# A change to a kernel

A Trainium2 kernel in raw Bass. Each change is traced through the code before it is run; then its result is given, and at the end why.

## The inputs

From the reference program:

~~~python
D_MODEL = 1024
BATCH = 1
SEQ = 256
DEPTH = 2
GRID_W = 64
N_MEM = 256
HEAD_DIM = 64
NORM_EPS = 1e-6
MEM_HEADS = 4
MEM_DIM = MEM_HEADS * HEAD_DIM
MIX_DIM = D_MODEL - MEM_DIM
NA_HEADS = MIX_DIM // HEAD_DIM
NA_WIN_H = 8
NA_WIN_W = 16
NA_QBLK_W = 16
NA_KBLK_W = NA_QBLK_W + NA_WIN_W
NA_IN = 3 * MIX_DIM + MEM_DIM
GLA_HEADS = 4
GLA_DK = MIX_DIM // 2 // GLA_HEADS
GLA_DV = MIX_DIM // GLA_HEADS
GLA_GATE_RANK = 16
GLA_TAU = 16.0
GLA_CHUNK = 64
GLA_IN = 2 * GLA_HEADS * GLA_DK + 2 * MIX_DIM + 2 * GLA_GATE_RANK + MEM_DIM
N_GROUPS = 4
EXPERTS_PER_GROUP = 8
N_EXPERTS = N_GROUPS * EXPERTS_PER_GROUP
TOP_K = 2
EXPERT_FF = 512
MOE_BLOCK = 256
N_NA_LAYERS = (DEPTH + 1) // 2
N_GLA_LAYERS = DEPTH // 2
kernel_name = "hybrid_na_gla_hmoe_encoder"
_drawn_inputs = setup_inputs
def setup_inputs(seed: int = 0) -> dict:
    key = jax.random.key(seed)
    ks = jax.random.split(key, 21)
    nrm = lambda k, shape, s: jax.random.normal(k, shape, jnp.float32) * s
    D = D_MODEL
    return {
        "x": nrm(ks[0], (BATCH, SEQ, D), 1.0),
        "mem": nrm(ks[1], (BATCH, N_MEM, D), 1.0),
        "mem_norm": 1.0 + nrm(ks[2], (D,), 0.02),
        "final_norm": 1.0 + nrm(ks[3], (D,), 0.02),
        "norm_mix": 1.0 + nrm(ks[4], (DEPTH, D), 0.02),
        "norm_ffn": 1.0 + nrm(ks[5], (DEPTH, D), 0.02),
        "w_mem_kv": nrm(ks[6], (DEPTH, D, 2 * MEM_DIM), D ** -0.5),
        "w_out": nrm(ks[7], (DEPTH, D, D), D ** -0.5),
        "na_w_in": nrm(ks[8], (N_NA_LAYERS, D, NA_IN), D ** -0.5),
        "na_rpb": nrm(ks[9], (N_NA_LAYERS, NA_HEADS, 2 * NA_WIN_H - 1, 2 * NA_WIN_W - 1), 0.1),
        "gla_w_in": nrm(ks[10], (N_GLA_LAYERS, D, GLA_IN), D ** -0.5),
        "gla_gate_up": nrm(ks[11], (N_GLA_LAYERS, 2, GLA_GATE_RANK, GLA_HEADS * GLA_DK), GLA_GATE_RANK ** -0.5),
        "gla_gate_bias": nrm(ks[12], (N_GLA_LAYERS, 2, GLA_HEADS * GLA_DK), 0.1),
        "gla_out_norm": 1.0 + nrm(ks[13], (N_GLA_LAYERS, GLA_DV), 0.02),
        "moe_w_group": nrm(ks[14], (DEPTH, D, N_GROUPS), D ** -0.5),
        "moe_b_group": nrm(ks[15], (DEPTH, N_GROUPS), 0.01),
        "moe_w_router": nrm(ks[16], (DEPTH, D, N_EXPERTS), D ** -0.5),
        "moe_b_router": nrm(ks[17], (DEPTH, N_EXPERTS), 0.01),
        "moe_w1": nrm(ks[18], (DEPTH, N_EXPERTS, D, EXPERT_FF), D ** -0.5),
        "moe_w3": nrm(ks[19], (DEPTH, N_EXPERTS, D, EXPERT_FF), D ** -0.5),
        "moe_w2": nrm(ks[20], (DEPTH, N_EXPERTS, EXPERT_FF, D), EXPERT_FF ** -0.5),
    }
def setup_inputs(seed=0):
    import zlib
    import numpy as np
    out = dict(_drawn_inputs(seed))
    spreads = {}
    factors = {'mem_norm': 8.0,
     'final_norm': 27.043,
     'moe_b_group': 29.672,
     'na_rpb': 4.206,
     'gla_gate_up': 4.6,
     'gla_gate_bias': 8.0,
     'gla_out_norm': 31.44,
     'moe_b_router': 8.0,
     'norm_ffn': 2.672}
    for name, (base, spread) in spreads.items():
        noise = np.random.default_rng([zlib.crc32(name.encode()), seed]).standard_normal(out[name].shape)
        drawn = base * np.exp(spread * noise) if base else spread * noise
        out[name] = __import__('jax').numpy.asarray(drawn.astype(out[name].dtype))
    for name, factor in factors.items():
        out[name] = (out[name] * factor).astype(out[name].dtype)
    return out
~~~

## The kernel

This version passes the check below. Parts that the changes do not touch are left out, as marked.

~~~python
from contextlib import ExitStack
import concourse.bass as bass
from concourse import mybir
F32 = mybir.dt.float32
I32 = mybir.dt.int32
ALU = mybir.AluOpType
ACT = mybir.ActivationFunctionType
AX_X = mybir.AxisListType.X
P = 128
D = 1024
T = 256
TT = T // P
KC = D // P
EPS = 1e-6
GRID = 64
DH = 64
MIX = 768
NPAIR = 6
MPAIR = 2
RPB_H, RPB_W = 15, 31
NA_DR = 6
HG, DK, DV, CH = 4, 96, 192, 64
NCH = T // CH
NG, EG = 4, 8
NE = NG * EG
FF = 512
E4 = 4
CAP = 32
NQ = NE // E4
SELS = 2 * NQ + 2
FILLS = 12
SLOT = 4096
RSLOTS = 6
SLOTS = 8
PAIRS = NQ // 2
LAPS = 2 * FILLS // SLOTS
BIG = 1e30
C_ID, C_ONE, C_TRI, C_IOTA, C_IOTAM, C_THR, C_NAM, C_MF, C_MB = 0, 128, 256, 384, 416, 448, 456, 520, 584
C_END = 648
NBANK = {0: (0, 2), 1: (4, 6), 2: (4, 6), 3: (0, 2), 4: (6, 0)}
# ... lines 41 to 47 stand in the diff
    c[:, C_ID:C_ID + P] = np.eye(P)
    c[:, C_ONE:C_ONE + P] = 1.0
    c[:, C_TRI:C_TRI + P] = np.triu(np.ones((P, P)), 1)
    c[:, C_IOTA:C_IOTA + 32] = np.arange(32)
    c[:, C_IOTAM:C_IOTAM + 32] = np.arange(32) - 64
    c[:, C_THR:C_THR + 8] = CAP * (np.arange(8) + 1)
    col = GRID - 1 - np.arange(P) % GRID
    start = np.clip(col - 8, 0, GRID - 16)
    key = np.arange(GRID)
    inside = (key[None] >= start[:, None]) & (key[None] < start[:, None] + 16)
    c[:, C_NAM:C_NAM + GRID] = np.where(inside, 0.0, -BIG)
    j = np.arange(P) % CH
    i = np.arange(CH)
    c[:, C_MF:C_MF + CH] = i[None] >= j[:, None]
    c[:, C_MB:C_MB + CH] = i[None] <= j[:, None]
    return c
def build(nc, x, mem, mem_norm, final_norm, norm_mix, norm_ffn, w_mem_kv, w_out, na_w_in, na_rpb, gla_w_in,
          gla_gate_up, gla_gate_bias, gla_out_norm, moe_w_group, moe_b_group, moe_w_router, moe_b_router,
          moe_w1, moe_w3, moe_w2, consts, out):
    with ExitStack() as ctx:
# ... lines 68 to 73 left out
        gcol = sb("gcol", [P, 5, KC])
        wlog = sb("wlog", [P, 2, KC, NG + NE])
        rbias = sb("rbias", [P, 2, NG + NE])
        gnorm = sb("gnorm", [P, DV])
# ... lines 78 to 91 left out
        arena = sb("arena", [P, ARENA])
# ... lines 93 to 109 left out
        rpbt = cut(0, 2 * NPAIR, NA_DR, GRID)
# ... lines 111 to 113 left out
        prob0 = cut(7680, 2, TT, T)
        pT0 = xs[:, 0, :].rearrange("p (h a k) -> p h a k", h=2, a=TT)
# ... lines 116 to 126 left out
        prob1 = mixT[:, 0:4, :].rearrange("p (h a) k -> p h a k", h=2)
        pT1 = cut(3072, 2, TT, T)
# ... lines 129 to 133 left out
        state = cut(5120, 2, 3, HG, DV, parts=DK)
# ... lines 135 to 145 left out
        lg = cut(4512, TT, NG + NE)
        t4a = cut(4600, TT, NG)
        goh = cut(4608, TT, NG)
        gpen = cut(4616, TT, NG)
# ... lines 150 to 165 left out
        s_x, s_mem, s_cst, s_rpb, s_small = sem("x_in"), sem("mem_in"), sem("const_in"), sem("rpb_in"), sem("small_in")
        s_gain = sem("gains_in")
# ... lines 168 to 173 left out
        dchain = sem("dve_chain")
# ... lines 175 to 191 left out
        at_ex = sem("exps")
        at_p = sem("probs")
        at_tr = sem("probsT_mm")
        at_pT = sem("probsT")
        at_o = sem("pv_mm")
        at_oT = sem("mixT")
        s_mask = sem("rpb_masked")
        res = [sem(f"mixed{i}") for i in range(2)]
        wo_mm = sem("wout_tile0")
# ... lines 201 to 208 left out
        kst_mm, kst_cp = sem("k_stateT_mm"), sem("k_stateT")
        a_mm, a_cp = sem("a_mm"), sem("a_masked")
        u_mm, u_st = sem("u_mm"), sem("state_ready")
        o_mm, o_sq, o_var, o_sd, o_mix = sem("o_mm"), sem("o_squares"), sem("o_variance"), sem("o_dev"), sem("o_mix")
        m_tr, m_cp = sem("mix_tr"), sem("mix_cp")
# ... lines 214 to 252 left out
        qkw = [[region(3 + p // 2, (p % 2) * 2048 + t * 1024, P, KC) for t in range(2)] for p in range(NPAIR)]
# ... lines 254 to 262 left out
        for p in range(NPAIR):
# ... lines 264 to 272 left out
        arrive0, arrive1 = [], []
# ... lines 274 to 279 left out
        for slot, _, _, _ in stream1:
            count[slot] += 16
            arrive1.append((ring_in[slot], count[slot]))
        base1 = list(count)
        first, more = Quads("first"), Quads("more")
        class Run:
            def __init__(self, sig, slot0, ring_in, ring_used, in_base, used_base):
                self.sig, self.slot0, self.ring_in, self.ring_used = sig, slot0, ring_in, ring_used
                self.in_base, self.used_base = in_base, used_base
            def fill(self, pair, n):
                slot = (self.slot0 + n) % SLOTS
                return slot, pair * (LAPS * 16) + ((n // SLOTS + 1) * 16 + self.in_base[slot])
            def used(self, pair, n):
                return pair * (2 * FILLS) + (self.used_base + n)
        main = [Run(first, PRE0 % SLOTS, ring_in, ring_used, base0, PRE0),
                Run(first, 5, ring_in, ring_used, base1, PRE1)]
        more_in, more_used = [sem(f"more_in{i}") for i in range(SLOTS)], sem("more_used")
        extra = Run(more, 0, more_in, more_used, [0] * SLOTS, SLOTS)
        w1v = [moe_w1[l].rearrange("e (p k) f -> p e (k f)", k=KC) for l in range(2)]
        w3v = [moe_w3[l].rearrange("e (p k) f -> p e (k f)", k=KC) for l in range(2)]
        w2v = [moe_w2[l].rearrange("e (j p) n -> j p e n", p=P) for l in range(2)]
# ... lines 301 to 316 stand in the diff
            for d in range(2):
                loads += [(gup[16 * d:16 * d + 16, d, :], gla_gate_up[0, d])]
            assert SMALL == 16 * (len(loads) + 2)
            return loads
        block = ctx.enter_context(nc.Block())
        @block.sync
        def _(sp):
            sp.dma_start(mixT_as_tokens, mem[0].rearrange("(a p) d -> p a d", p=P)).then_inc(s_mem, 16)
            sp.dma_start(xres[:], x[0].rearrange("(a p) d -> p a d", p=P)).then_inc(s_x, 16)
            def fill(stream):
                for slot, need, dst, src in stream:
                    if need:
                        sp.wait_ge(ring_used, need)
                    sp.dma_start(dst, src).then_inc(ring_in[slot], 16)
            def quad_fills(rn, l, pair, g, n0):
                for f in range(FILLS):
                    slot, _ = rn.fill(pair, n0 + f)
                    sp.wait_ge(rn.ring_used, rn.used(pair, n0 + f - SLOTS + 1))
                    dst = slot_view(slot).rearrange("p (e n) -> p e n", e=E4)
                    if f < 8:
                        src = (w1v, w3v)[f // 4][l][:, bass.ds(g * E4, E4), (f % 4) * 1024:(f % 4) * 1024 + 1024]
                    else:
                        src = w2v[l][f - 8][:, bass.ds(g * E4, E4), :]
                    sp.dma_start(dst, src).then_inc(rn.ring_in[slot], 16)
# ... lines 341 to 368 left out
        def _(pool):
# ... lines 370 to 372 left out
            for r in range(2):
                for i in range(NA_DR):
                    src = bass.AP(tensor=na_rpb.tensor, offset=na_rpb.offset + (i + 5 - r) * RPB_W + 15 - (GRID - 1),
                                  ap=[[1, GRID], [RPB_H * RPB_W, 2 * NPAIR], [1, GRID]])
                    pool.dma_start(rpbt[64 * r:64 * r + 64, :, i, :], src).then_inc(s_rpb, 16)
# ... lines 378 to 380 left out
            nc.gpsimd.tensor_tensor(rows_of, rows_of, cst[:, C_NAM:C_NAM + GRID].unsqueeze(1).to_broadcast(
                [P, 2 * NPAIR * NA_DR, GRID]), ALU.add).then_inc(s_mask, 1)
            for dst, src in small_loads():
                pool.dma_start(dst, src).then_inc(s_small, 16)
            with nc.allow_non_contiguous_dma(reason="768 gate biases, feature on the partition"):
                for d in range(2):
                    pool.dma_start(gbias[:, d, :], gla_gate_bias[0, d].rearrange("(h p) -> p h", p=DK)).then_inc(s_small, 16)
# ... lines 388 to 394 left out
        def _(pe):
            def arrived(a):
                pe.wait_ge(*a)
            def transpose_tile(i, src, a, bank):
                for k in range(KC):
                    t = pe.transpose(ps[:, bank + k // 4, (k % 4) * P:(k % 4) * P + P], src[:, a, k::KC], ident)
                t.then_inc(n_tr, 1)
            def transposes(i, src):
                for a in range(TT):
                    pe.wait_ge(n_xs, TT * i_xs[i] + a + 1)
                    transpose_tile(i, src, a, NBANK[i][a])
            def mem_kv(l):
                w = kvw[l]
                if l == 0:
                    arrived(arrive0[0])
# ... lines 410 to 415 left out
                                      start=k == 0, stop=k == KC - 1)
                t.then_inc(kv_mm[l], 1)
                for a in range(TT):
                    for k in range(KC):
                        t = pe.matmul(ps[:, KVB[l] + 1, a * 256:a * 256 + 256], memT[:, k, a * P:(a + 1) * P], w[:, k, 256:512],
                                      start=k == 0, stop=k == KC - 1)
                t.then_inc(ring_used, 1)
            def token_rows(w, n0, a, half, bank):
                for k in range(KC):
                    t = pe.matmul(ps[:, bank, 0:384], hT[:, k, a * P:(a + 1) * P],
                                  w[:, k, n0 + 384 * half:n0 + 384 * half + 384], start=k == 0, stop=k == KC - 1)
                return t
            def scores(l, p, q_of, k_of):
                for a in range(TT):
                    for h in range(2):
                        r = slice(64 * h, 64 * h + 64)
# ... lines 432 to 438 stand in the diff
                        for kt in range(TT):
# ... lines 440 to 445 stand in the diff
                        t = pe.matmul(ps[64 * h:64 * h + 64, 6, 0:T], v_of(h, kt), pT[:, h, kt, :],
                                      start=kt == 0, stop=kt == TT - 1)
                t.then_inc(at_o, 1)
            def out_proj(l, a, chunks, last):
                for c in chunks:
                    for half in range(2):
                        t = pe.matmul(ps[:, WOB[l][a] + half, :], mixT[:, c, a * P:(a + 1) * P],
                                      wow[l][c // 4][:, c % 4, 512 * half:512 * half + 512],
                                      start=c == 6, stop=c == last)
                return t
            def logits(l, a):
                pe.wait_ge(s_small, SMALL)
                pe.wait_ge(n_hT, TT * (2 * l + 2) + a + 1)
                for k in range(KC):
                    t = pe.matmul(ps[:, RTB[l], a * 64:a * 64 + NG + NE], hT[:, k, a * P:(a + 1) * P], wlog[:, l, k, :],
                                  start=k == 0, stop=k == KC - 1)
# ... lines 462 to 534 left out
            def v_na(p):
                return lambda h, kt: v0[:, kt, p * P + 64 * h:p * P + 64 * h + 64]
            def v_mem(l, m):
                return lambda h, kt: vm[:, l, kt, m * P + 64 * h:m * P + 64 * h + 64]
            pe.wait_ge(s_cst, 16)
            transposes(0, mixT_as_tokens)
            transposes(1, xs)
            pe.wait_ge(n_hT, TT)
            mem_kv(0)
            pe.wait_ge(n_hT, TT * 2)
            arrived(arrive0[2])
            for m in range(MPAIR):
                for k in range(KC):
                    t = pe.matmul(ps[:, 2, m * T:(m + 1) * T], mqw0[:, k, m * P:(m + 1) * P], hT[:, k, :],
                                  start=k == 0, stop=k == KC - 1)
            t.then_inc(mq_mm, 1)
            pe.wait_ge(mq_cp[0], 1)
            pe.wait_ge(kv_cp[0], 2)
            scores(0, 0, mqT0[:, 0, :], kTm[:, 0, 0, :])
            arrived(arrive0[1])
            for m in range(MPAIR):
                if m == 1:
                    pe.wait_ge(v_cp[0], 1)
# ... lines 558 to 568 stand in the diff
                if p % 2 == 0:
                    arrived(arrive0[3 + 2 * p + 3])
                if p >= 2:
                    pe.wait_ge(qk_cp, 2 * (p - 1))
                for t_ in range(2):
                    for k in range(KC):
                        t = pe.matmul(ps[:, p % 2, t_ * T:(t_ + 1) * T], qkw[p][t_][:, k, :], hT[:, k, :],
# ... lines 576 to 593 stand in the diff
            logits(0, 0)
            out_proj(0, 1, (5,), 5).then_inc(ring_used, 2)
            pe.wait_ge(res[0], 2)
            transpose_tile(2, xres, 1, NBANK[2][1])
            route(0)
            experts(0)
            pe.wait_ge(moe_done[0], 1)
            transposes(3, xs)
            pe.wait_ge(n_hT, TT * 4)
            arrived(arrive1[0])
            for k in range(KC):
                t = pe.matmul(ps[0:32, 4, 0:T], rw1[:, k, 0:32], hT[:, k, :], start=k == 0, stop=k == KC - 1)
            t.then_inc(r_mm, 1)
            for m in range(MPAIR):
                for k in range(KC):
                    t = pe.matmul(ps[:, 5, m * T:(m + 1) * T], rw1[:, k, 32 + m * P:32 + (m + 1) * P], hT[:, k, :],
                                  start=k == 0, stop=k == KC - 1)
# ... lines 611 to 616 left out
            t.then_inc(z_mm, 1)
            arrived(arrive1[1])
            pe.wait_ge(mq_cp[1], 1)
            for h in range(HG):
                for t_ in range(2):
                    for k in range(KC):
                        t = pe.matmul(ps[0:DK, 4 + h, t_ * T:(t_ + 1) * T],
                                      qkw1[:, k, t_ * 384 + h * DK:t_ * 384 + (h + 1) * DK], hT[:, k, :],
                                      start=k == 0, stop=k == KC - 1)
                if h < HG - 1:
                    t.then_inc(gq_mm, 1)
            t.then_inc(ring_used, 2)
            pe.wait_ge(z_sb, 2)
            scores(1, N1, mqT1[:, 0, :], kTm[:, 1, 0, :])
            arrived(arrive1[2])
            for i in range(2 * TT):
                if i >= 2:
# ... lines 634 to 646 stand in the diff
                    t.then_inc(kst_mm, 1)
            def out_gate(i):
                if i >= 2:
                    pe.wait_ge(g_cp, i - 1)
                t = token_rows(vgw1, MIX, i // 2, i % 2, i % 2)
                t.then_inc(g_mm, 1)
            def update(i):
                step, d = i // 2, i % 2
                n = step if d == 0 else NCH - 1 - step
                if i >= 2:
                    pe.wait_ge(u_st, i - 1)
                r = (n % 2) * 64
                for h in range(HG):
                    t = pe.matmul(ps[0:DK, 4 + 2 * d + h // 2, (h % 2) * DV:(h % 2 + 1) * DV],
# ... lines 661 to 669 stand in the diff
                for h in range(HG):
                    for n in range(NCH):
                        c = slice(h * T + n * CH, h * T + (n + 1) * CH)
                        r = (n % 2) * 64
# ... lines 674 to 683 stand in the diff
            update(4)
            update(5)
            out_gate(3)
            pe.wait_ge(a_cp, 1)
            pe.wait_ge(q_st, 2)
            pe.wait_ge(u_st, 6)
            pe.wait_ge(g_cp, 4)
            for a in range(TT):
                for h in range(HG):
                    for half in range(2):
                        n = 2 * a + half
                        r = 64 * half
                        o = ps[r:r + 64, OB[a] + h // 2, (h % 2) * DV:(h % 2 + 1) * DV]
                        c = slice(h * T + n * CH, h * T + (n + 1) * CH)
                        inter = ([(0, n - 1)] if n > 0 else []) + ([(1, NCH - 2 - n)] if n < NCH - 1 else [])
                        pe.matmul(o, asum[r:r + 64, h, a, :], v1[r:r + 64, a, h * DV:(h + 1) * DV],
                                  start=True, stop=False)
                        for j, (d, s_) in enumerate(inter):
                            t = pe.matmul(o, qs[:, d, c], state[:, d, s_, h, :], start=False, stop=j == len(inter) - 1)
                if a == 0:
# ... lines 704 to 721 stand in the diff
            logits(1, 0)
            out_proj(1, 1, (5,), 5).then_inc(ring_used, 2)
            pe.wait_ge(res[1], 2)
            transpose_tile(4, xres, 1, NBANK[4][1])
            route(1)
# ... lines 727 to 735 stand in the diff
                src = norm_src(i)
                for a in range(TT):
                    if i in (2, 4):
                        act_e.wait_ge(res[i // 2 - 1], a + 1)
                    nc.scalar.activation(xs[:, a, :], src[:, a, :], ACT.Square,
                                         accum_out=st[:, 2 * i + a:2 * i + a + 1]).then_inc(n_sq, 1)
                act_e.wait_ge(n_var, i + 1)
                nc.scalar.activation(st[:, 24 + 2 * i:26 + 2 * i], st[:, 12 + 2 * i:14 + 2 * i], ACT.Sqrt).then_inc(n_sd, 1)
            def copy_kv(l):
                act_e.wait_ge(kv_mm[l], 1)
                nc.scalar.copy(kTm[:, l].rearrange("p m t -> p (m t)"), ps[:, KVB[l], :]).then_inc(kv_cp[l], 1)
                act_e.wait_ge(ring_used, (1, main[0].used(PAIRS - 1, KV_FILL + 1))[l])
                nc.scalar.copy(vm[:, l].rearrange("p a n -> p (a n)"), ps[:, KVB[l] + 1, :]).then_inc(kv_cp[l], 1)
            def exps(l, n, prob, raw):
                act_e.wait_ge(at_mx, n + 1)
                for h in range(2):
                    for a in range(TT):
                        i = 2 * h + a
                        src = ps[:, 2 + h, a * T:(a + 1) * T] if raw else prob[:, h, a, :]
                        nc.scalar.activation(prob[:, h, a, :], src, ACT.Exp, bias=st[:, 40 + i:41 + i],
                                             scale=DH ** -0.5 if raw else 1.0,
                                             accum_out=st[:, 44 + i:45 + i]).then_inc(at_ex, 1)
            def copy_pT(l, n, pT):
                act_e.wait_ge(at_tr, n + 1)
                nc.scalar.copy(pT.rearrange("p h a k -> p (h a k)"),
# ... lines 761 to 763 left out
            def copy_o(l, n, c):
                act_e.wait_ge(at_o, n + 1)
                if c < NPAIR:
                    nc.scalar.copy(by_row(mixT[:, c, :]), by_row(ps[:, 6, 0:T])[:, :, ::-1]).then_inc(at_oT, 1)
                else:
                    nc.scalar.copy(mixT[:, c, :], ps[:, 6, 0:T]).then_inc(at_oT, 1)
# ... lines 770 to 808 left out
            for m in range(MPAIR):
                exps(0, m, prob0, True)
# ... lines 811 to 815 left out
                copy_pT(0, m, pT0)
                copy_o(0, m, 6 + m)
            for p in range(NPAIR):
# ... lines 819 to 825 left out
                if p >= 1:
                    copy_pT(0, n - 1, pT0)
                    copy_o(0, n - 1, p - 1)
                exps(0, n, prob0, False)
            copy_pT(0, N1 - 1, pT0)
            copy_o(0, N1 - 1, NPAIR - 1)
# ... lines 832 to 849 left out
                else:
                    act_e.wait_ge(ring_used, B1 + 3)
                nc.scalar.mul(qT[:, h, :], ps[0:DK, 4 + h, 0:T], DK ** -0.5).then_inc(gq_cp, 1)
                nc.scalar.copy(kT[:, h, :], ps[0:DK, 4 + h, T:2 * T]).then_inc(gq_cp, 1)
            copy_qk(0)
            copy_qk(1)
            act_e.wait_ge(d_b, 2)
            nc.scalar.activation(qs, bcum, ACT.Exp, scale=1 / 16).then_inc(e_done, 1)
            act_e.wait_ge(d_mid, 2)
            nc.scalar.activation(ki, qi, ACT.Exp, scale=-1 / 16).then_inc(e_done, 1)
            act_e.wait_ge(e_done, 2)
            nc.scalar.activation(qi, qi, ACT.Exp, scale=1 / 16).then_inc(e_done, 1)
            act_e.wait_ge(d_last, 2)
            nc.scalar.activation(ks, ks, ACT.Exp, scale=1 / 16).then_inc(e_done, 1)
            copy_qk(2)
            copy_qk(3)
# ... lines 866 to 875 stand in the diff
                               ps[:, KSTB[i], 0:HG * DK]).then_inc(kst_cp, 1)
# ... lines 877 to 882 stand in the diff
            copy_gate(1)
            act_e.wait_ge(g_cp, 2)
            nc.scalar.activation(sig1[:, 0, :], g1[:, 0, :], ACT.Sigmoid).then_inc(g_ex, 1)
            copy_gate(2)
            copy_gate(3)
            act_e.wait_ge(g_cp, 4)
            nc.scalar.activation(sig1[:, 1, :], g1[:, 1, :], ACT.Sigmoid).then_inc(g_ex, 1)
            table(ACT.Sqrt)
            for a in range(TT):
                if a == 0:
                    act_e.wait_ge(o_mm, 1)
                else:
                    act_e.wait_ge(ring_used, B1 + 8)
                for h in range(HG):
                    i = HG * a + h
                    nc.scalar.activation(sqj[:, i * DV:(i + 1) * DV], ps[:, OB[a] + h // 2, (h % 2) * DV:(h % 2 + 1) * DV],
# ... lines 899 to 901 left out
            for a in range(TT):
                act_e.wait_ge(m_tr, a + 1)
                for b, n in ((0, 4), (1, 2)):
                    nc.scalar.copy(mixT[:, 4 * b:4 * b + n, a * P:(a + 1) * P],
                                   ps[:, (6, 0)[a] + b, 0:n * P].rearrange("p (c t) -> p c t", t=P)).then_inc(m_cp, 1)
            norm(4)
            route(1)
            act_e.dma_start(fnorm, final_norm.rearrange("(o d) -> o d", o=1).to_broadcast([P, D])).then_inc(s_fn, 16)
# ... lines 910 to 923 left out
        def _(dve):
# ... lines 925 to 936 left out
            def columns(i, a, hdst):
                dve.wait_ge(n_tr, TT * i + a + 1)
                b = NBANK[i][a]
                V.tensor_tensor(hdst[:, :, a * P:(a + 1) * P],
                                ps[:, b:b + 2, :].rearrange("p b (k t) -> p (b k) t", t=P),
                                gcol[:, i, :].unsqueeze(2).to_broadcast([P, KC, P]), ALU.mult).then_inc(n_hT, 1)
            def scale_tokens(i, dst):
                r = norm_scale(i)
                for a in range(TT):
                    V.tensor_scalar(dst[:, a, :], norm_src(i)[:, a, :], r[:, a:a + 1], None, ALU.mult).then_inc(n_xs, 1)
            def softmax_max(l, n, prob, raw):
# ... lines 948 to 953 left out
                for h in range(2):
                    for a in range(TT):
                        bias = rpbt[:, 2 * (n - MPAIR) + h, 2 - 2 * a:6 - 2 * a, :].rearrange("p r c -> p (r c)")
                        link(V.scalar_tensor_tensor(prob[:, h, a, :], ps[:, 2 + h, a * T:(a + 1) * T], DH ** -0.5, bias,
                                                    ALU.mult, ALU.add))
                link(V.tensor_reduce(st[:, 36:40].rearrange("p (h a) -> p h a", h=2), prob, AX_X, ALU.max))
                V.tensor_scalar(st[:, 40:44], st[:, 36:40], -1.0, None, ALU.mult).then_inc(at_mx, 1)
            def softmax_div(l, n, prob):
                dve.wait_ge(at_ex, 4 * (n + 1))
                link(V.reciprocal(st[:, 60:64], st[:, 44:48]))
                V.tensor_tensor(prob.rearrange("p h a k -> p (h a) k"), prob.rearrange("p h a k -> p (h a) k"),
                                st[:, 60:64].unsqueeze(2).to_broadcast([P, 4, T]), ALU.mult).then_inc(at_p, 1)
            def add_mixed(l):
                i = 2 * l + 2
                for a in range(TT):
                    if a == 0 and l == 0:
                        dve.wait_ge(ring_used, PRE0 - 2)
                    elif a == 0:
                        dve.wait_ge(wo_mm, 1)
                    else:
                        dve.wait_ge(ring_used, (PRE0, PRE1)[l])
                    V.tensor_tensor(xres[:, a, :], xres[:, a, :],
# ... lines 976 to 981 stand in the diff
                link(V.tensor_tensor(tmp, vals, top.unsqueeze(2).to_broadcast([P, TT, n]), ALU.is_equal))
                im = iotam[:, 0:n].unsqueeze(1).to_broadcast([P, TT, n])
                link(V.tensor_tensor(tmp, tmp, im, ALU.mult))
                link(V.tensor_reduce(sc[:, 15, :], tmp, AX_X, ALU.min))
                link(V.tensor_tensor(dst, im, sc[:, 15, :].unsqueeze(2).to_broadcast([P, TT, n]), ALU.is_equal))
# ... lines 987 to 994 stand in the diff
                                                rbias[:, l, :], ALU.mult, ALU.add))
                lgg, lge = lg[:, :, 0:NG], lg[:, :, NG:NG + NE]
                link(V.tensor_reduce(sc[:, 0, :], lgg, AX_X, ALU.max))
                V.tensor_tensor(t4a, lgg, sc[:, 0, :].unsqueeze(2).to_broadcast([P, TT, NG]), ALU.subtract).then_inc(rt_d[l], 1)
                one_hot(goh, lgg, sc[:, 0, :], NG, gpen)
                link(V.tensor_scalar(gpen, goh, BIG, -BIG, ALU.mult, ALU.add))
                for a in range(TT):
                    for src, dst, by, op in ((lge, me, goh, ALU.mult), (me, me, gpen, ALU.add)):
                        link(V.tensor_tensor(dst[:, a, :].rearrange("p (g e) -> p g e", g=NG),
                                             src[:, a, :].rearrange("p (g e) -> p g e", g=NG),
                                             by[:, a, :].unsqueeze(2).to_broadcast([P, NG, EG]), op))
                link(V.tensor_reduce(sc[:, 3, :], me, AX_X, ALU.max))
                one_hot(oh1, me, sc[:, 3, :], NE, t32a)
                link(V.scalar_tensor_tensor(t32b, oh1, -2 * BIG, me, ALU.mult, ALU.add))
                link(V.tensor_reduce(sc[:, 4, :], t32b, AX_X, ALU.max))
                V.tensor_tensor(sc[:, 5, :], sc[:, 4, :], sc[:, 3, :], ALU.subtract).then_inc(rt_d[l], 1)
# ... lines 1011 to 1020 left out
            def gates(l):
# ... lines 1022 to 1028 left out
                link(V.tensor_tensor(t32a, oh1, sc[:, 9, :].unsqueeze(2).to_broadcast([P, TT, NE]), ALU.mult))
                link(V.tensor_tensor(t32b, oh2, sc[:, 10, :].unsqueeze(2).to_broadcast([P, TT, NE]), ALU.mult))
                link(V.tensor_tensor(wtok[:, :, 0:NE], t32a, t32b, ALU.add))
            def further_rounds(l):
                link(V.tensor_tensor(cmp8, ntmp[:, 0:1].to_broadcast([P, 8]), cst[:, C_THR:C_THR + 8], ALU.is_gt))
# ... lines 1034 to 1039 left out
            def select(rn, g):
                V.tensor_tensor(sel, iota.unsqueeze(1).unsqueeze(1).to_broadcast([P, TT, E4, CAP]),
                                ppos[:, :, bass.ds(g * E4, E4)].unsqueeze(3).to_broadcast([P, TT, E4, CAP]),
                                ALU.is_equal).then_inc(rn.sig.sel_ready, 1)
            def select_w(rn, g, count):
                dve.wait_ge(rn.sig.sel_ready, count)
                V.tensor_tensor(selw, sel, wtok[:, :, bass.ds(g * E4, E4)].unsqueeze(3).to_broadcast([P, TT, E4, CAP]),
                                ALU.mult).then_inc(rn.sig.sel_ready, 1)
            def quad(rn, l, c, pair, n0, g, sel_count):
                dve.wait_ge(rn.sig.gathered, c + 1)
                for b in range(2):
                    V.tensor_tensor(xsel[:, 4 * b:4 * b + 4, :], ps[:, b, :].rearrange("p (k t) -> p k t", t=P),
                                    gcol[:, 2 + 2 * l, 4 * b:4 * b + 4].unsqueeze(2).to_broadcast([P, 4, P]),
# ... lines 1053 to 1078 left out
                dve.wait_ge(rt_n[l], 1)
                lo, hi = rounds(dve, l)
                with dve.If(hi > lo):
                    with dve.Fori(lo, hi) as r:
                        V.tensor_scalar(ppos, ppos, -float(CAP), None, ALU.add).then_inc(next_round, 1)
                        dve.wait_ge(next_round, r + 1)
                        select(extra, 0)
                        select_w(extra, 0, r * SELS + 1)
                        with dve.Fori(0, PAIRS) as pair:
                            for s in range(2):
                                quad(extra, l, r * NQ + pair * 2 + s, r * PAIRS + pair, s * FILLS, pair * 2 + s,
                                     r * SELS + pair * 4 + (2 + 2 * s))
                V.tensor_copy(ntmp[:, 0:1], xres[:, 0, 0:1]).then_inc(moe_done[l], 1)
            V.memset(scrap[:], 1.0).then_inc(s_scrap, 1)
            dve.wait_ge(s_mem, 16)
            dve.wait_ge(s_cst, 16)
# ... lines 1095 to 1101 stand in the diff
            for n in range(MPAIR):
                softmax_max(0, n, prob0, True)
                softmax_div(0, n, prob0)
            dve.wait_ge(s_mask, 1)
            for n in range(MPAIR, N1):
                softmax_max(0, n, prob0, False)
                softmax_div(0, n, prob0)
            add_mixed(0)
            route(0)
            experts(0)
            dve.wait_ge(moe_done[0], 1)
            scale_tokens(3, xs)
            for a in range(TT):
                columns(3, a, hT)
            dve.wait_ge(z_mm, 1)
            for d in range(2):
                V.tensor_tensor(qs[:, d].rearrange("p (h t) -> p h t", t=T),
                                ps[0:DK, 2 * d:2 * d + 2, :].rearrange("p b (h t) -> p (b h) t", t=T),
                                gbias[:, d, :].unsqueeze(2).to_broadcast([DK, HG, T]), ALU.add).then_inc(z_sb, 1)
# ... lines 1121 to 1131 left out
            for d in range(2):
                b = chunked(bcum, d)
                V.tensor_tensor(chunked(qi, d), b, b[:, :, MID[d]:MID[d] + 1].to_broadcast([DK, HG * NCH, CH]),
                                ALU.subtract).then_inc(d_mid, 1)
            for d in range(2):
                b = chunked(bcum, d)
                V.tensor_tensor(chunked(ks, d), b[:, :, LAST[d]:LAST[d] + 1].to_broadcast([DK, HG * NCH, CH]), b,
                                ALU.subtract).then_inc(d_last, 1)
            dve.wait_ge(gq_cp, 2 * HG)
            for i, (e, by, s) in enumerate(((qs, qT, None), (ki, kT, k_in), (qi, qT, q_in), (ks, kT, k_st))):
                dve.wait_ge(e_done, i + 1)
                if i == 0:
                    for d in range(2):
                        link(V.tensor_copy(st_dec[:, d, :].unsqueeze(2), chunked(qs, d)[:, :, LAST[d]:LAST[d] + 1]))
                    s = q_st
                for d in range(2):
                    V.tensor_tensor(e[:, d], e[:, d], by.rearrange("p h t -> p (h t)"), ALU.mult).then_inc(s, 1)
# ... lines 1149 to 1154 stand in the diff
                                     ps[:, 2 + d, :].rearrange("p (h c) -> p h c", c=CH),
                                     cst[:, (C_MF, C_MB)[d]:(C_MF, C_MB)[d] + CH].unsqueeze(1).to_broadcast([P, HG * TT, CH]),
                                     ALU.mult))
            V.tensor_tensor(asum, amask[:, 0], amask[:, 1], ALU.add).then_inc(a_cp, 1)
            def new_state(i):
                step, d = i // 2, i % 2
                n = step if d == 0 else NCH - 1 - step
                dve.wait_ge(u_mm, i + 1)
                u = ps[0:DK, 4 + 2 * d:6 + 2 * d, 0:2 * DV].rearrange("p b (h v) -> p b h v", h=2)
                if step == 0:
                    V.tensor_copy(state[:, d, step].rearrange("p (b h) v -> p b h v", h=2), u).then_inc(u_st, 1)
                    return
                dve.wait_ge(u_st, i - 1)
                for h in range(HG):
                    ins = V.scalar_tensor_tensor(state[:, d, step, h, :], state[:, d, step - 1, h, :],
                                                 st_dec[:, d, h * NCH + n:h * NCH + n + 1], u[:, h // 2, h % 2, :],
                                                 ALU.mult, ALU.add)
                ins.then_inc(u_st, 1)
            def gate(a):
                dve.wait_ge(g_ex, a + 1)
                link(V.tensor_tensor(g1[:, a, :], g1[:, a, :], sig1[:, a, :], ALU.mult))
                link(V.tensor_tensor(g1[:, a, :].rearrange("p (h v) -> p h v", v=DV),
                                     g1[:, a, :].rearrange("p (h v) -> p h v", v=DV),
                                     gnorm[:].unsqueeze(1).to_broadcast([P, HG, DV]), ALU.mult))
# ... lines 1179 to 1184 left out
            for a in range(TT):
                dve.wait_ge(o_sq, HG * (a + 1))
                V.tensor_scalar(st[:, 72 + HG * a:76 + HG * a], st[:, 64 + HG * a:68 + HG * a], 1.0 / DV, EPS,
# ... lines 1188 to 1190 left out
                o = ps[:, OB[a]:OB[a] + 2, 0:2 * DV].rearrange("p b (h v) -> p b h v", h=2)
                r = st[:, 88 + HG * a:88 + HG * a + HG].rearrange("p (b h) -> p b h", h=2)
                link(V.tensor_tensor(sig1[:, a].rearrange("p (b h v) -> p b h v", b=2, h=2), o,
                                     r.unsqueeze(3).to_broadcast([P, 2, 2, DV]), ALU.mult))
# ... lines 1195 to 1223 left out
NAMES = ["x", "mem", "mem_norm", "final_norm", "norm_mix", "norm_ffn", "w_mem_kv", "w_out", "na_w_in", "na_rpb",
         "gla_w_in", "gla_gate_up", "gla_gate_bias", "gla_out_norm", "moe_w_group", "moe_b_group", "moe_w_router",
         "moe_b_router", "moe_w1", "moe_w3", "moe_w2", "consts"]
~~~

## The check

Each version is built for the chip and then run in the instruction-level simulator with its race detector on. The run must end, and the outputs must be finite and agree with the reference within bounds. A version can fail by a data race, a semaphore race, a deadlock, NaN or inf, wrong values, a read of memory that it has not written, or a refusal by the build. The simulator fills memory that was never written with NaN and refuses most reads of bytes that still belong to an earlier tile. The race detector takes semaphore waits and drains, with what follows from them, as order. Queue order serves between TensorE's matmuls and transposes, except in the row-tile case below; on another engine it does not order a compute instruction's write after an earlier compute instruction's read, whatever the distance. It also counts as data races, when nothing orders them, two engines on one PSUM bank and 32-partition quadrant, reads included; two matmuls from different row tiles of one tiling mode into one bank and quadrant; and two Pool instructions in which different Q7 cores both read or both write the same 16 partitions, the cores being counted from each operand's start partition. A wait on an engine's compute instruction covers its earlier compute instructions. Most reads of SBUF or PSUM bytes last written under another tensor's name are refused, padding included.

## Change 1, to the kernel above

~~~diff
--- before.py
+++ after.py
@@ -41,7 +41,7 @@
 KVB, WOB, OB, KSTB, RTB = (0, 2), ((0, 2), (4, 2)), (2, 0), (0, 1, 7, 6), (0, 4)
 i_xs = {0: 0, 1: 1, 3: 2}
 N1 = NPAIR + MPAIR
-SMALL = 16 * 13
+SMALL = 16 * 16
 def make_consts():
     import numpy as np
     c = np.zeros((P, C_END), np.float32)
@@ -301,16 +301,12 @@
         def rounds(eng, l):
             hi = eng.value_load(nround[0:1, l:l + 1], min_val=0, max_val=(l + 1) * (T // CAP - 1))
             return (eng.value_load(nround[0:1, 0:1], min_val=0, max_val=T // CAP - 1) if l else 0), hi
-        def gain_loads():
-            loads = [(gcol[:, 0, :], mem_norm.rearrange("(p k) -> p k", k=KC))]
+        def small_loads():
+            loads = [(gnorm[:], gla_out_norm[0:1, :].to_broadcast([P, DV])),
+                     (gcol[:, 3, :], norm_mix[1].rearrange("(p k) -> p k", k=KC))]
             for l in range(2):
-                loads += [(gcol[:, 1 + 2 * l, :], norm_mix[l].rearrange("(p k) -> p k", k=KC)),
-                          (gcol[:, 2 + 2 * l, :], norm_ffn[l].rearrange("(p k) -> p k", k=KC))]
-            return loads
-        def small_loads():
-            loads = [(gnorm[:], gla_out_norm[0:1, :].to_broadcast([P, DV]))]
-            for l in range(2):
-                loads += [(wlog[:, l, :, 0:NG], moe_w_group[l].rearrange("(p k) n -> p k n", k=KC)),
+                loads += [(gcol[:, 2 + 2 * l, :], norm_ffn[l].rearrange("(p k) -> p k", k=KC)),
+                          (wlog[:, l, :, 0:NG], moe_w_group[l].rearrange("(p k) n -> p k n", k=KC)),
                           (wlog[:, l, :, NG:NG + NE], moe_w_router[l].rearrange("(p k) n -> p k n", k=KC)),
                           (rbias[:, l, 0:NG], moe_b_group[l:l + 1, :].to_broadcast([P, NG])),
                           (rbias[:, l, NG:NG + NE], moe_b_router[l:l + 1, :].to_broadcast([P, NE]))]
@@ -432,7 +428,7 @@
                         t = pe.matmul(ps[:, 2 + h, a * T:(a + 1) * T], q_of[r, a * P:(a + 1) * P], k_of[r, :],
                                       start=True, stop=True)
                 t.then_inc(at_sc, 1)
-            def weighted(l, p, prob, pT, v_of, n):
+            def probs_T(n, prob):
                 pe.wait_ge(at_p, n + 1)
                 for h in range(2):
                     for a in range(TT):
@@ -440,6 +436,7 @@
                             t = pe.transpose(ps[:, 4 + h, kt * T + a * P:kt * T + a * P + P],
                                              prob[:, h, a, kt * P:(kt + 1) * P], ident)
                 t.then_inc(at_tr, 1)
+            def weighted(n, pT, v_of):
                 pe.wait_ge(at_pT, n + 1)
                 for h in range(2):
                     for kt in range(TT):
@@ -558,11 +555,12 @@
                 token_rows(vw0, 0, m, 0, 0)
                 t = token_rows(vw0, 0, m, 1, 1)
                 t.then_inc((v_mm[0], ring_used)[m], m + 1)
-                if m == 1:
-                    pe.wait_ge(at_oT, 1)
-                weighted(0, m, prob0, pT0, v_mem(0, m), m)
+                probs_T(m, prob0)
                 if m == 0:
                     scores(0, 1, mqT0[:, 1, :], kTm[:, 0, 1, :])
+                else:
+                    pe.wait_ge(at_oT, 1)
+                weighted(m, pT0, v_mem(0, m))
             pe.wait_ge(v_cp[0], TT)
             for p in range(NPAIR):
                 n = MPAIR + p
@@ -576,18 +574,24 @@
                                       start=k == 0, stop=k == KC - 1)
                 t.then_inc(qk_mm if p % 2 == 0 else ring_used, 1)
                 if p >= 1:
-                    pe.wait_ge(at_oT, n - 1)
-                    weighted(0, n - 1, prob0, pT0, v_na(p - 1), n - 1)
+                    probs_T(n - 1, prob0)
                 pe.wait_ge(qk_cp, 2 * (p + 1))
                 scores(0, n, qk[:, p % 2, 0, :], qk[:, p % 2, 1, :])
+                if p >= 1:
+                    pe.wait_ge(at_oT, n - 1)
+                    weighted(n - 1, pT0, v_na(p - 1))
             arrived(arrive0[15])
             arrived(arrive0[16])
+            pe.wait_ge(at_oT, N1 - 2)
+            out_proj(0, 0, (6, 7, 0, 1, 2, 3), 5)
+            probs_T(N1 - 1, prob0)
             pe.wait_ge(at_oT, N1 - 1)
-            out_proj(0, 0, (6, 7, 0, 1, 2, 3, 4), 5)
-            weighted(0, N1 - 1, prob0, pT0, v_na(NPAIR - 1), N1 - 1)
+            out_proj(0, 0, (4,), 5)
+            weighted(N1 - 1, pT0, v_na(NPAIR - 1))
+            out_proj(0, 1, (6,), 5)
             pe.wait_ge(at_oT, N1)
             out_proj(0, 0, (5,), 5).then_inc(ring_used, 2)
-            out_proj(0, 1, (6, 7, 0, 1, 2), 5)
+            out_proj(0, 1, (7, 0, 1, 2), 5)
             pe.wait_ge(res[0], 1)
             transpose_tile(2, xres, 0, NBANK[2][0])
             out_proj(0, 1, (3, 4), 5)
@@ -634,13 +638,15 @@
                     pe.wait_ge(v_cp[1], i - 1)
                 token_rows(vgw1, 0, i // 2, i % 2, i % 2).then_inc(v_mm[1], 1)
             pe.wait_ge(gq_cp, 2 * HG)
-            weighted(1, N1, prob1, pT1, v_mem(1, 0), N1)
+            probs_T(N1, prob1)
             scores(1, N1 + 1, mqT1[:, 1, :], kTm[:, 1, 1, :])
+            weighted(N1, pT1, v_mem(1, 0))
             pe.wait_ge(k_st, 2)
             pe.wait_ge(v_cp[1], 2 * TT)
-            pe.wait_ge(at_oT, N1 + 1)
             for d in range(2):
                 for a in range(TT):
+                    if (d, a) == (1, 1):
+                        pe.wait_ge(at_oT, N1 + 1)
                     for h in range(HG):
                         t = pe.transpose(ps[:, KSTB[2 * d + a], h * DK:(h + 1) * DK],
                                          ks[:, d, h * T + a * P:h * T + a * P + P], ident[0:DK, 0:DK])
@@ -661,9 +667,9 @@
                                   ksT[r:r + 64, d, n // 2, h, :], v1[r:r + 64, n // 2, h * DV:(h + 1) * DV],
                                   start=True, stop=True)
                 t.then_inc(u_mm, 1)
-            pe.wait_ge(kst_cp, 4)
+            pe.wait_ge(kst_cp, 1)
             out_gate(0)
-            weighted(1, N1 + 1, prob1, pT1, v_mem(1, 1), N1 + 1)
+            probs_T(N1 + 1, prob1)
             pe.wait_ge(q_in, 2)
             pe.wait_ge(k_in, 2)
             for d in range(2):
@@ -674,10 +680,12 @@
                         t = pe.matmul(ps[r:r + 64, 2 + d, (h * TT + n // 2) * CH:(h * TT + n // 2 + 1) * CH],
                                       ki[:, d, c], qi[:, d, c], start=True, stop=True)
                 t.then_inc(a_mm, 1)
+            pe.wait_ge(kst_cp, 4)
+            weighted(N1 + 1, pT1, v_mem(1, 1))
+            out_gate(1)
             pe.wait_ge(at_oT, N1 + 2)
             update(0)
             update(1)
-            out_gate(1)
             update(2)
             update(3)
             out_gate(2)
@@ -704,18 +712,22 @@
                     t.then_inc(o_mm, 1)
                 else:
                     t.then_inc(ring_used, 5)
-            for a in range(TT):
+            arrived(arrive1[3])
+            arrived(arrive1[4])
+            def mix_columns(a):
                 pe.wait_ge(o_mix, a + 1)
                 for c in range(6):
                     t = pe.transpose(ps[:, (6, 0)[a] + c // 4, (c % 4) * P:(c % 4) * P + P], g1[:, a, c * P:(c + 1) * P],
                                      ident)
                 t.then_inc(m_tr, 1)
-                pe.wait_ge(m_cp, 2 * a + 2)
-                if a == 0:
-                    arrived(arrive1[3])
-                    arrived(arrive1[4])
-                    out_proj(1, 0, (6, 7, 0, 1, 2, 3, 4, 5), 5).then_inc(wo_mm, 1)
-            out_proj(1, 1, (6, 7, 0, 1, 2), 5)
+            out_proj(1, 0, (6, 7), 5)
+            mix_columns(0)
+            out_proj(1, 1, (6, 7), 5)
+            mix_columns(1)
+            pe.wait_ge(m_cp, 2)
+            out_proj(1, 0, (0, 1, 2, 3, 4, 5), 5).then_inc(wo_mm, 1)
+            pe.wait_ge(m_cp, 4)
+            out_proj(1, 1, (0, 1, 2), 5)
             pe.wait_ge(res[1], 1)
             transpose_tile(4, xres, 0, NBANK[4][0])
             out_proj(1, 1, (3, 4), 5)
@@ -727,9 +739,9 @@
             experts(1)
         @block.scalar
         def _(act_e):
+            act_e.dma_start(gcol[:, 0, :], mem_norm.rearrange("(p k) -> p k", k=KC)).then_inc(s_gain, 16)
             act_e.dma_start(cst[:], consts).then_inc(s_cst, 16)
-            for dst, src in gain_loads():
-                act_e.dma_start(dst, src).then_inc(s_gain, 16)
+            act_e.dma_start(gcol[:, 1, :], norm_mix[0].rearrange("(p k) -> p k", k=KC)).then_inc(s_gain, 16)
             def table(func):
                 nc.scalar.activation(scrap[:, 1:2], scrap[:, 0:1], func).then_inc(s_scrap, 1)
             def norm(i):
@@ -866,10 +878,10 @@
             for i in range(2 * TT):
                 act_e.wait_ge(v_mm[1], i + 1)
                 nc.scalar.copy(v1[:, i // 2, (i % 2) * 384:(i % 2) * 384 + 384], ps[:, i % 2, 0:384]).then_inc(v_cp[1], 1)
-            exps(1, N1, prob1, True)
+                if i == 1:
+                    exps(1, N1, prob1, True)
             copy_pT(1, N1, pT1)
             copy_o(1, N1, 6)
-            exps(1, N1 + 1, prob1, True)
             for i in range(4):
                 act_e.wait_ge(kst_mm, i + 1)
                 nc.scalar.copy(ksT[:, i // 2, i % 2].rearrange("p h c -> p (h c)"),
@@ -877,6 +889,7 @@
             def copy_gate(i):
                 act_e.wait_ge(g_mm, i + 1)
                 nc.scalar.copy(g1[:, i // 2, (i % 2) * 384:(i % 2) * 384 + 384], ps[:, i % 2, 0:384]).then_inc(g_cp, 1)
+            exps(1, N1 + 1, prob1, True)
             copy_gate(0)
             copy_pT(1, N1 + 1, pT1)
             copy_o(1, N1 + 1, 7)
@@ -976,6 +989,7 @@
                                     ps[:, WOB[l][a]:WOB[l][a] + 2, :].rearrange("p b n -> p (b n)"),
                                     ALU.add).then_inc(res[l], 1)
                     if a == 0:
+                        dve.wait_ge(s_small, SMALL)
                         columns(i, 0, hT)
                 columns(i, 1, hT)
             def one_hot(dst, vals, top, n, tmp):
@@ -987,8 +1001,6 @@
             def route(l):
                 i = 2 * l + 2
                 rms = norm_scale(i)
-                if l == 0:
-                    dve.wait_ge(s_small, SMALL)
                 dve.wait_ge(rt_mm[l], 1)
                 for a in range(TT):
                     link(V.scalar_tensor_tensor(lg[:, a, :], ps[:, RTB[l], a * 64:a * 64 + NG + NE], rms[:, a:a + 1],
@@ -1095,7 +1107,7 @@
             scale_tokens(0, mixT_as_tokens)
             dve.wait_ge(s_x, 16)
             scale_tokens(1, xs)
-            dve.wait_ge(s_gain, 16 * 5)
+            dve.wait_ge(s_gain, 16 * 2)
             for i, hdst in ((0, memT), (1, hT)):
                 for a in range(TT):
                     columns(i, a, hdst)
@@ -1149,6 +1161,7 @@
             for m in range(MPAIR):
                 softmax_max(1, N1 + m, prob1, True)
                 softmax_div(1, N1 + m, prob1)
+            dve.wait_ge(at_o, N1 + 2)
             for d in range(2):
                 dve.wait_ge(a_mm, d + 1)
                 link(V.tensor_tensor(amask[:, d].rearrange("p h a c -> p (h a) c"),
~~~

### Trace

Step 1. Hunks in order.
- `SMALL` goes from 208 to 256.
- `gain_loads` goes; `gcol` columns 2, 3 and 4 join `small_loads` on `s_small`.
- `weighted` is split into `probs_T` (banks 4, 5) and `weighted` (bank 6).
- Memory-head loop: `scores(0,1)` or the `at_oT` wait sits between the two halves.
- Pair loop: `scores(n)` precedes `weighted(n-1)`; layer 0 `out_proj` is regrouped.
- Layer 1: `weighted(N1)` follows the second scores; the `at_oT` wait moves to the fourth k transpose.
- `kst_cp` wait falls to 1 before `out_gate(0)`; `weighted(N1+1)` follows the a matmuls; `out_gate(1)` precedes the updates.
- Layer 1 tail: chunks 6 and 7 are projected first; `mix_columns` is split out.
- ACT: two gain DMAs; both layer 1 `exps` move.
- DVE: the `s_small` wait moves into `add_mixed`; `s_gain` is 32; a new wait `at_o, N1 + 2` precedes `amask`.

Step 2. Does the count match? `small_loads` gives 2 + 2*5 + 2 = 14, plus two `gbias` DMAs, so 16 DMAs and 256. The builder's assert holds. `s_gain` receives two DMAs, and 32 is their full total, so no partial completion can satisfy it.

Step 3. Are the gains loaded before each read? `columns(0)` and `columns(1)` read columns 0 and 1, after 32. `columns(2)` sits in `add_mixed(0)` after the new `dve.wait_ge(s_small, SMALL)`. `columns(3)`, `columns(4)`, `quad` and `route` come later on DVE. `norm_ffn` still goes to 2 and 4, and `norm_mix[1]` to 3. The printed part of the Pool program needs only the mask work before these loads, so the earlier DVE wait adds no cycle there.

Step 4. Memory heads, layer 0. For m=0: `probs_T(0)` waits `at_p` 1, so DVE and ACT have finished with banks 2, 3 before `scores(0,1)` rewrites them. Can `exps(0,1)` overwrite `prob0` while it is transposed? It waits `at_mx` 2, which needs `at_sc` from scores issued after `probs_T(0)`; a wait on a PE instruction covers earlier ones. For m=1, `weighted(1)` waits `at_oT` 1, so bank 6 is drained.

Step 5. Pair loop. At p=0, n=2, no split work occurs. At p=1, n=3: `probs_T(2)` writes banks 4, 5, whose reader `copy_pT(1)` finished, since `weighted(1)` waited `at_pT` 2. Then `qk_cp` 4, `scores(3)` into banks 2, 3 (free by `at_p` 3), `at_oT` 2, `weighted(2)`. At p=5, n=7 the values are `at_p` 7, `qk_cp` 12, `at_oT` 6.
Does `copy_pT(n)` overwrite `pT0` still being read? It waits `at_tr` n+1, from a transpose after `weighted(n-1)`, so no.
Could it deadlock? ACT does `copy_pT(n-1)`, `copy_o(n-1)`, `exps(n)`; PE does `probs_T(n-1)`, `scores(n)`, `weighted(n-1)`. `copy_o` needs a `weighted` that needs only the preceding `copy_pT`. The qk copies are in omitted ACT lines; `copy_pT` follows that gap, and PE's `qk_cp` need precedes only the scores. No printed cycle appears.

Step 6. Layer 0 projection. `WOB[0]` is (0, 2). `at_oT` 6 covers m=0, 1 and pairs 0 to 3: chunks 6, 7, 0, 1, 2, 3. Banks 0, 1 last held qk; `qk_cp` 12 covers those copies. `at_oT` 7 precedes chunk 4. Is `out_proj(0,1,(6,))` into banks 2, 3 safe while DVE may read scores 7? `probs_T(7)` waited `at_p` 8, after those reads. The start flag is still on chunk 6 alone, and the open groups have separate banks, which the Trainium skill's PSUM page requires of groups that each clear their bank in the same quadrants. Chunk 7 follows `at_oT` 8. `ring_used` gains 2 at chunk 5 as before.

Step 7. Layer 1, start. ACT copies v tiles 0 and 1, then runs `exps(N1)`. PE's tiles 2 and 3 need `v_cp` 1 and 2, already given. `exps` needs `at_mx` 9 from DVE, whose printed multiplies need `gq_cp` 8 and `e_done` 4, both earlier on ACT. No cycle. `probs_T(8)` follows `gq_cp` 8, freeing banks 4, 5; `scores(9)` follows `at_p` 9, freeing banks 2, 3. `weighted(8)` uses bank 6, free by `gq_cp`.

Step 8. k transposes use `KSTB` banks 0, 1, 7, 6. Banks 0, 1 are covered by `v_cp` 4, bank 7 by `gq_cp`. Only (1,1) uses bank 6 and it waits `at_oT` 9. ACT issues `copy_o(8)` before the kst copies, so that wait is served. Could the earlier kst copies overwrite DVE's operands? `exps(8)` already waited `at_mx` 9, after all those multiplies; `at_o` 9 covers `pT1`'s first use.

Step 9. `kst_cp` 1 frees bank 0, the only bank of `out_gate(0)`. Meanwhile ACT may read banks 1, 7, 6, which are different. `probs_T(9)` writes 4, 5 after `at_pT` 9; the a matmuls write 2, 3 after `at_p` 10. `kst_cp` 4 then frees bank 6 for `weighted(9)` and bank 1 for `out_gate(1)`. ACT's order kst copies, `exps(9)`, `copy_gate(0)`, `copy_pT(9)`, `copy_o(9)`, `copy_gate(1)` matches PE's production.

Step 10. Formerly `a_mm` implied `weighted(9)` was finished, so `amask` could reuse whatever it reads. Now it precedes it. Is that order lost? `dve.wait_ge(at_o, N1 + 2)`, value 10, restores it; `at_o` reaches 10 exactly with `weighted(9)`, which needs ACT's `at_pT` but nothing later from DVE. `new_state` follows.

Step 11. Updates write banks 4 to 7: `at_pT` 10 and `at_oT` 10 cover 4 to 6, `kst_cp` 4 covers 7. From i=2 each update waits `u_st` i-1, so opposite row tiles in one bank are separated by a DVE read, not by PE order alone.

Step 12. Layer 1 tail. `WOB[1]` is (4, 2). `out_proj(1,0,(6,7))` writes banks 4, 5, released by `u_st` 6; mixT chunks 6, 7 are ready by `at_oT` 10. Does the earlier arrival wait hang? The last `ring_used` increment before the old wait was the 5 in the o loop, still ahead of it. `out_proj(1,1,(6,7))` writes banks 2, 3, where o tile 0 was; `mix_columns(0)` has waited `o_mix` 1. The increment's line is omitted; as mixed-row readiness it follows the printed o read. `mix_columns(1)` into banks 0, 1 follows `o_mix` 2. Chunks 0 to 5 follow `m_cp` 2 and 4, two copies per tile.

Step 13. Forecast: no fault is found. The riskiest new access is DVE's `amask` write beside the delayed `weighted(N1+1)`, closed by `dve.wait_ge(at_o, N1 + 2)`; next are banks 2, 3 in the tail, closed by `o_mix`. Omitted aliases leave a small doubt. A pass is expected.

Verdict before the run: it passes the check (chance of passing: 88 in 100).

### Result

The version passed the check.

## Why change 1 passed

A near version failed with a data race:

~~~text
RaceCondition: Single-core race (core 0)
WRITE(arena) without proper synchronization with prior op WRITE(arena) which is Activation instruction #163, but this WRITE is only synchronized with Activation instructions through #161.
Prior Instruction I-3892 : ACT TensorCopy wait:S[probsT_mm]>=10 out=[dt.float32@arena_set+3072:[[15360, 128], [1, 1024]]] in=[dt.float32@ps_set+2048:[[4096, 128], [1, 1024]]]  update:S[probsT]++1
Current Instruction I-4651 : DVE TensorTensor wait:S[a_mm]>=1 out=[dt.float32@arena_set+3072:[[15360, 128], [1, 512]]] in=[dt.float32@ps_set+1024:[[4096, 128], [1, 512]], dt.float32@cst_set+520:[[648, 128], [0, 8], [1, 64]]] op=AluOpType.mult  update:S[dve_chain]++1
~~~

From that version to this one:

~~~diff
--- before.py
+++ after.py
@@ -1162,4 +1162,5 @@
                 softmax_max(1, N1 + m, prob1, True)
                 softmax_div(1, N1 + m, prob1)
+            dve.wait_ge(at_o, N1 + 2)
             for d in range(2):
                 dve.wait_ge(a_mm, d + 1)
~~~

The weakest place is `pT1`, set by `pT1 = cut(3072, 2, TT, T)`: 1024 floats from arena offset 3072. `copy_pT(1, N1 + 1, pT1)` writes them on ACT and `weighted(N1 + 1, pT1, v_mem(1, 1))` reads them. The definition of `amask` is left out, but the message puts its first write at the same offset.

Before the change, `weighted` for `N1 + 1` stood ahead of the a matmuls on PE. It waited `at_pT` 10, so DVE's wait on `a_mm` covered both the copy and the reads. The change puts the a matmuls between `probs_T(N1 + 1, prob1)` and `weighted`, so `a_mm` proves only that the probabilities were transposed.

The near version shows the gap. DVE I-4651, waiting `a_mm` >= 1, writes 512 floats per partition at 3072 while ACT I-3892, waiting `probsT_mm` >= 10, writes 1024 there. DVE was ordered with ACT only through #161, and the copy is #163.

`dve.wait_ge(at_o, N1 + 2)` closes it. `at_o` reaches 10 on the last matmul of that `weighted`, which follows `at_pT` 10, so copy and reads are finished. The wait needs nothing later from DVE, so it adds no cycle. The rule is the check's: semaphore waits and what follows from them give the order. That the PE reads would also have raced is likely; the message names only the two writes.

On a chip. No chip run of this version is shown, and a pass in the simulator leaves that open.

The trace in hindsight. The forecast was right, and step 10 decided it: it saw that `a_mm` no longer implied a finished `weighted` and that `at_o` 10 restores the order. It did not name `pT1`, or the ACT copy that the near version met first. No step's conclusion proved false, but step 5 reasoned too narrowly: PE's `qk_cp` wait stands ahead of `weighted(n - 1)` as well as the scores, so that `weighted` needs more than the preceding `copy_pT`, and the order holds only if ACT's qk copies precede that `copy_o`. Step 3 leaned on omitted Pool lines, step 5 on omitted qk copies, step 10 on the omitted place of `amask`, and step 12 on the omitted `o_mix` increment. The pass settles, for the simulator, the doubts about omitted aliases and about cycles in the reordered waits.

To carry over. When work is moved behind an instruction whose semaphore another engine waits on, list what that wait used to cover; if the waiter reuses the moved work's buffer, it needs a wait that covers the moved work.
